# Final RMS norm tail: part of the token range summed into PSUM columns, rooted on GpSimd and spread back by an identity matmul

A Trainium2 kernel in Tile, reviewed for correctness before it was run.

## The reference

~~~python
import jax, jax.numpy as jnp
from jax import lax
import numpy as np
D_MODEL = 2048
BATCH = 1
SEQ = 256
DEPTH = 1
DEC_BATCH = 1
DEC_SEQ = 64
PAST_LEN = 256
CHUNK = 64
Q_BLOCK = 128
SB_HEAD_DIM = 128
SB_HEADS = D_MODEL // 256
SB_WIDTH = SB_HEADS * SB_HEAD_DIM
SGU_GROUP_DIM = 128
SGU_GROUPS = D_MODEL // 256
SGU_WIDTH = SGU_GROUPS * SGU_GROUP_DIM
SGU_LEN = 128
D_FF = -(-8 * D_MODEL // (3 * 256)) * 256
IN_COLS = 3 * SB_WIDTH + 2 * SGU_WIDTH + 2 * D_MODEL
EPS = 1e-6
kernel_name = "stickbreak_sgu_hybrid_stream_step"
def rmsnorm(x, g):
    x32 = x.astype(jnp.float32)
    y = x32 * lax.rsqrt(jnp.mean(x32 * x32, axis=-1, keepdims=True) + EPS)
    return (y * g.astype(jnp.float32)).astype(x.dtype)
def stick_breaking_block(q_blk, q_pos, k, v, k_pos):
    z = jnp.einsum('bqhd,bkhd->bhqk', q_blk.astype(jnp.float32), k.astype(jnp.float32)) * (SB_HEAD_DIM ** -0.5)
    mask = k_pos[None, :] < q_pos[:, None]
    log_beta = jax.nn.log_sigmoid(z)
    log_stay = jnp.where(mask, jax.nn.log_sigmoid(-z), 0.0)
    log_rest = lax.cumsum(log_stay, axis=3, reverse=True) - log_stay
    w = jnp.where(mask, jnp.exp(log_beta + log_rest), 0.0)
    o = jnp.einsum('bhqk,bkhd->bqhd', w, v.astype(jnp.float32))
    return o.astype(q_blk.dtype)
def stick_breaking_prompt(q, k, v):
    B, S = q.shape[0], q.shape[1]
    nb = S // Q_BLOCK
    pos = jnp.arange(S)
    qb = q.reshape(B, nb, Q_BLOCK, SB_HEADS, SB_HEAD_DIM).transpose(1, 0, 2, 3, 4)
    pb = pos.reshape(nb, Q_BLOCK)
    out = lax.map(lambda a: stick_breaking_block(a[0], a[1], k, v, pos), (qb, pb))
    return out.transpose(1, 0, 2, 3, 4).reshape(B, S, SB_HEADS, SB_HEAD_DIM)
def stick_breaking_sample(q, k_new, v_new, cache_k_l, cache_v_l):
    past = cache_k_l.shape[1]
    t = q.shape[1]
    k = jnp.concatenate([cache_k_l, k_new], axis=1)
    v = jnp.concatenate([cache_v_l, v_new], axis=1)
    return stick_breaking_block(q, past + jnp.arange(t), k, v, jnp.arange(past + t))
def spatial_gate(u, vn, w_s, b_s):
    B, T = vn.shape[0], vn.shape[1]
    L = min(T, SGU_LEN)
    nb = T // L
    c = jnp.arange(L) // CHUNK
    mask = c[None, :] <= c[:, None]
    w = jnp.where(mask, w_s[:, :L, :L], 0.0)
    vg = vn.reshape(B, nb, L, SGU_GROUPS, SGU_GROUP_DIM)
    s = jnp.einsum('gts,bnsgc->bntgc', w, vg) + b_s[:, :L].T[None, None, :, :, None]
    return u * s.reshape(B, T, SGU_WIDTH)
def layer(x, l, cache_k, cache_v, norm_mix, w_in, b_gate, sgu_norm, w_spatial, b_spatial,
          w_branch_a, w_branch_b, w_out, norm_ffn, w_gate_up, w_down):
    B, T = x.shape[0], x.shape[1]
    xn = rmsnorm(x, norm_mix[l])
    proj = xn @ w_in[l]
    q, k, v, u, vs, g = jnp.split(proj, [SB_WIDTH, 2 * SB_WIDTH, 3 * SB_WIDTH,
                                         3 * SB_WIDTH + SGU_WIDTH, 3 * SB_WIDTH + 2 * SGU_WIDTH], axis=-1)
    q = q.reshape(B, T, SB_HEADS, SB_HEAD_DIM)
    k = k.reshape(B, T, SB_HEADS, SB_HEAD_DIM)
    v = v.reshape(B, T, SB_HEADS, SB_HEAD_DIM)
    if cache_k is None:
        a = stick_breaking_prompt(q, k, v)
    else:
        a = stick_breaking_sample(q, k, v, cache_k[l], cache_v[l])
    a = a.reshape(B, T, SB_WIDTH)
    u = jax.nn.gelu(u)
    vs = rmsnorm(jax.nn.gelu(vs), sgu_norm[l])
    bb = spatial_gate(u, vs, w_spatial[l], b_spatial[l])
    gates = jax.nn.sigmoid(g + b_gate[l])
    g_a, g_b = gates[..., :D_MODEL], gates[..., D_MODEL:]
    merged = g_a * (a @ w_branch_a[l]) + g_b * (bb @ w_branch_b[l])
    h = x + merged @ w_out[l]
    hn = rmsnorm(h, norm_ffn[l])
    gu = hn @ w_gate_up[l]
    h = h + (jax.nn.silu(gu[..., :D_FF]) * gu[..., D_FF:]) @ w_down[l]
    return h, k, v, vs
def trunk(x, cache_k, cache_v, norm_mix, w_in, b_gate, sgu_norm, w_spatial, b_spatial,
          w_branch_a, w_branch_b, w_out, norm_ffn, w_gate_up, w_down, norm_final):
    ks, vs_list, svs = [], [], []
    for l in range(DEPTH):
        x, k, v, sv = layer(x, l, cache_k, cache_v, norm_mix, w_in, b_gate, sgu_norm, w_spatial,
                            b_spatial, w_branch_a, w_branch_b, w_out, norm_ffn, w_gate_up, w_down)
        ks.append(k)
        vs_list.append(v)
        svs.append(sv)
    return rmsnorm(x, norm_final), jnp.stack(ks), jnp.stack(vs_list), jnp.stack(svs)
def setup_inputs(seed: int = 0) -> dict:
    key = jax.random.key(seed)
    ks = jax.random.split(key, 20)
    f32 = jnp.float32
    n = lambda k, shape, s: (jax.random.normal(k, shape, f32) * s)
    return {
        "x_prompt": n(ks[0], (BATCH, SEQ, D_MODEL), 1.0),
        "x_sample": n(ks[1], (DEC_BATCH, DEC_SEQ, D_MODEL), 1.0),
        "cache_k": n(ks[2], (DEPTH, DEC_BATCH, PAST_LEN, SB_HEADS, SB_HEAD_DIM), 1.0),
        "cache_v": n(ks[3], (DEPTH, DEC_BATCH, PAST_LEN, SB_HEADS, SB_HEAD_DIM), 1.0),
        "norm_mix": 1.0 + n(ks[4], (DEPTH, D_MODEL), 0.02),
        "w_in": n(ks[5], (DEPTH, D_MODEL, IN_COLS), D_MODEL ** -0.5),
        "b_gate": n(ks[6], (DEPTH, 2 * D_MODEL), 0.02),
        "sgu_norm": 1.0 + n(ks[7], (DEPTH, SGU_WIDTH), 0.02),
        "w_spatial": n(ks[8], (DEPTH, SGU_GROUPS, SGU_LEN, SGU_LEN), SGU_LEN ** -0.5),
        "b_spatial": 1.0 + n(ks[9], (DEPTH, SGU_GROUPS, SGU_LEN), 0.1),
        "w_branch_a": n(ks[10], (DEPTH, SB_WIDTH, D_MODEL), SB_WIDTH ** -0.5),
        "w_branch_b": n(ks[11], (DEPTH, SGU_WIDTH, D_MODEL), SGU_WIDTH ** -0.5),
        "w_out": n(ks[12], (DEPTH, D_MODEL, D_MODEL), D_MODEL ** -0.5),
        "norm_ffn": 1.0 + n(ks[13], (DEPTH, D_MODEL), 0.02),
        "w_gate_up": n(ks[14], (DEPTH, D_MODEL, 2 * D_FF), D_MODEL ** -0.5),
        "w_down": n(ks[15], (DEPTH, D_FF, D_MODEL), D_FF ** -0.5),
        "norm_final": 1.0 + n(ks[16], (D_MODEL,), 0.02),
    }
def reference(x_prompt, x_sample, cache_k, cache_v, norm_mix, w_in, b_gate, sgu_norm, w_spatial,
              b_spatial, w_branch_a, w_branch_b, w_out, norm_ffn, w_gate_up, w_down, norm_final):
    y_prompt, k_prompt, v_prompt, _ = trunk(
        x_prompt, None, None, norm_mix, w_in, b_gate, sgu_norm, w_spatial, b_spatial,
        w_branch_a, w_branch_b, w_out, norm_ffn, w_gate_up, w_down, norm_final)
    y_sample, k_sample, v_sample, sgu_v_sample = trunk(
        x_sample, cache_k, cache_v, norm_mix, w_in, b_gate, sgu_norm, w_spatial, b_spatial,
        w_branch_a, w_branch_b, w_out, norm_ffn, w_gate_up, w_down, norm_final)
    return (y_prompt, y_sample, k_prompt, v_prompt, k_sample, v_sample, sgu_v_sample)
_drawn_inputs = setup_inputs
def setup_inputs(seed=0):
    import zlib
    import numpy as np
    out = dict(_drawn_inputs(seed))
    spreads = {}
    factors = {'norm_mix': 2.743, 'b_gate': 8.0, 'sgu_norm': 2.84, 'norm_ffn': 4.174, 'norm_final': 2.903}
    for name, (base, spread) in spreads.items():
        noise = np.random.default_rng([zlib.crc32(name.encode()), seed]).standard_normal(out[name].shape)
        drawn = base * np.exp(spread * noise) if base else spread * noise
        out[name] = __import__('jax').numpy.asarray(drawn.astype(out[name].dtype))
    for name, factor in factors.items():
        out[name] = (out[name] * factor).astype(out[name].dtype)
    return out
~~~

## The kernel before

This version passed the check below.

~~~python
from contextlib import ExitStack
import concourse.bass as bass
import concourse.tile as tile
from concourse import mybir
from concourse._compat import with_exitstack
F32 = mybir.dt.float32
F32R = mybir.dt.float32r
AF = mybir.ActivationFunctionType
ALU = mybir.AluOpType
P = 128
TP = 256
TS = 64
T = TP + TS
D = 2048
KD = D // P
H = 8
HALF = 8
FF = 5632
KF = FF // P
SLICES = ((0, 16), (16, 16), (32, 12))
PAST = 256
EPS = 1e-6
NEG = -1.0e30
QSCALE = 128.0 ** -0.5
WARM = 10
START_BUFS = 8
@with_exitstack
def stream_step(ctx: ExitStack, tc: tile.TileContext, xT, w_in, w_a, w_b, w_out, w_gu, w_down,
                gains, ws_t, bs, ck_t, cv, y_t, k_t, v_t, sv_t):
    nc = tc.nc
    pool = lambda name, bufs=1, **kw: ctx.enter_context(tc.tile_pool(name=name, bufs=bufs, **kw))
    const = pool("const")
    wraw = pool("wraw", 3)
    wsplit = pool("wsplit", 4)
    big = pool("big")
    tmp = pool("tmp", 2)
    psum = pool("psum", space=bass.MemoryType.PSUM)
    def acc():
        return psum.tile([P, 512], F32, tag="acc", bufs=3, name="acc")
    def aux():
        return psum.tile([P, 512], F32, tag="aux", bufs=4, name="aux")
    def aux1():
        return psum.tile([P, 512], F32, tag="aux1", bufs=1, name="aux1")
    state = {"tick": 0}
    later: dict[int, list] = {}
    def at(tick, fn, *a):
        assert tick > state["tick"], (tick, state["tick"])
        later.setdefault(tick, []).append((fn, a))
    def tick():
        state["tick"] += 1
        for fn, a in later.pop(state["tick"], ()):
            fn(*a)
    def weights(src, n, view=lambda t: t):
        raw = wraw.tile([P, HALF * P], F32, tag="raw", name="raw")
        d = nc.sync.dma_start(out=view(raw[:, : n * P]), in_=src)
        if state["tick"] < 4:
            tc.keep_in_program_order(d)
        wh = wsplit.tile([P, HALF * P], F32R, tag="wh", name="wh")
        wl = wsplit.tile([P, HALF * P], F32R, tag="wl", name="wl")
        nc.scalar.copy(out=wh[:, : n * P], in_=raw[:, : n * P])
        nc.vector.tensor_tensor(out=wl[:, : n * P], in0=raw[:, : n * P],
                                in1=wh[:, : n * P].bitcast(F32), op=ALU.subtract)
        return wh, wl
    def product(ps, w, j, x, first, last):
        wh, wl = w
        a, b = wh[:, j * P : (j + 1) * P], wl[:, j * P : (j + 1) * P]
        nc.tensor.matmul(ps[:, :T], a, x[0], start=first, stop=False)
        nc.tensor.matmul(ps[:, :T], a, x[1], start=False, stop=False)
        nc.tensor.matmul(ps[:, :T], b, x[0], start=False, stop=last)
    def block(src, act):
        ps = acc()
        nk = len(act)
        for k0 in range(0, nk, HALF):
            n = min(HALF, nk - k0)
            w = weights(src[:, k0 * P : (k0 + n) * P], n)
            for j in range(n):
                product(ps, w, j, act[k0 + j], k0 + j == 0, k0 + j == nk - 1)
            tick()
        return ps[:, :T]
    def slot(tag):
        return big.tile([P, T], F32R, tag=tag, bufs=32, name=tag)
    def pair(name):
        return big.tile([P, 2 * T], F32, tag="D", bufs=8, name=name)
    def halves(n, name):
        out, both = [], []
        for i in range(n):
            if i % 2 == 0:
                t = pair(name)
                both.append(t)
            out.append(t[:, i % 2 * T : (i % 2 + 1) * T])
        return out, both
    def split(tag, src):
        hi, lo = slot(tag), slot(tag)
        nc.scalar.copy(out=hi, in_=src)
        nc.vector.tensor_tensor(out=lo, in0=src, in1=hi.bitcast(F32), op=ALU.subtract)
        return hi, lo
    def gained(tag, src, gain):
        hi, lo = slot(tag), slot(tag)
        nc.scalar.activation(out=hi, in_=src, func=AF.Copy, scale=gain)
        nc.vector.scalar_tensor_tensor(out=lo, in0=src, scalar=gain, in1=hi.bitcast(F32),
                                       op0=ALU.mult, op1=ALU.subtract)
        return hi, lo
    def t320(tag, bufs=2, dt=F32):
        return tmp.tile([P, T], dt, tag=tag, bufs=bufs, name=tag)
    const.tile([P, 72], F32, name="margin")
    mones = const.tile([P, P], F32, name="mones")
    tc.keep_in_program_order(nc.gpsimd.memset(mones, -1.0))
    gain = const.tile([P, 88], F32, name="gain")
    nc.scalar.dma_start(out=gain, in_=gains)
    g_mix, g_ffn, g_fin = gain[:, 0:16], gain[:, 16:32], gain[:, 32:48]
    g_sgu, b_gate = gain[:, 48:56], gain[:, 56:88]
    eps_t = const.tile([P, 1], F32, name="eps_t")
    nc.gpsimd.memset(eps_t, EPS)
    mhalf = const.tile([P, T // 32], F32, name="mhalf")
    nc.gpsimd.memset(mhalf, -0.5)
    warm = const.tile([P, 1], F32, name="warm")
    nc.scalar.activation(out=warm, in_=eps_t, func=AF.Square)
    class Norm:
        def __init__(self, name, total, width):
            self.name, self.width = name, width
            self.total, self.part, self.turned = total, t320("ev"), t320("bb")
        def fold(self, n):
            src = self.total if n == 64 else self.part
            dst = self.part if n == 64 else self.turned
            nc.scalar.copy(out=dst[0:n], in_=src[n : 2 * n])
            return lambda: nc.vector.tensor_tensor(out=dst[0:n], in0=src[0:n], in1=dst[0:n], op=ALU.add)
        def root(self):
            c = t320("ev")
            nc.vector.transpose(out=c[0:32], in_=self.turned[0:32])
            ms, col = (const.tile([P, T // 32], F32, tag=t, name=t) for t in ("ms", "root"))
            nc.vector.tensor_reduce(out=ms[0:32], in_=c[0:32].rearrange("t (b p) -> t b p", p=32),
                                    axis=mybir.AxisListType.X, op=ALU.add)
            nc.vector.tensor_scalar(out=ms[0:32], in0=ms[0:32], scalar1=1.0 / self.width, scalar2=EPS,
                                    op0=ALU.mult, op1=ALU.add)
            nc.gpsimd.tensor_tensor(out=col[0:32], in0=ms[0:32], in1=mhalf[0:32], op=ALU.pow)
            self.col = col
        def spread(self):
            for q in range(32, P, 32):
                tc.keep_in_program_order(nc.scalar.copy(out=self.col[q : q + 32], in_=self.col[0:32]))
            r = const.tile([P, T], F32, tag="rms", bufs=2, name=self.name)
            tc.keep_in_program_order(nc.vector.transpose(
                out=r, in_=self.col.unsqueeze(2).broadcast_to([P, T // 32, 32])))
            return r
    def norm(name, total, width):
        r = Norm(name, total, width)
        r.fold(64)()
        r.fold(32)()
        r.root()
        return r
    class Squares:
        def __init__(self, name):
            self.total = const.tile([P, T], F32, tag="total", bufs=2, name=name)
            self.n = 0
        def add(self, src, engine=None):
            if self.n == 0:
                nc.scalar.activation(out=self.total, in_=src, func=AF.Square)
            else:
                sq = t320("sq", 1)
                nc.scalar.activation(out=sq, in_=src, func=AF.Square)
                (engine or nc.gpsimd).tensor_tensor(out=self.total, in0=self.total, in1=sq, op=ALU.add)
            self.n += 1
    w_qkv = w_in[0 : 3 * H].rearrange("(b h) p k -> b p h k", h=H)
    xs = []
    first = [[acc(), acc()], [aux(), aux()], [aux(), aux()]]
    totx = const.tile([P, T], F32, tag="total", bufs=2, name="totx")
    xp = [pair("x") for _ in range(KD // 2)]
    dummy = aux1()
    unit = nc.const_aps.tensor(1.0, [P, P], F32)
    for _ in range(WARM):
        nc.tensor.matmul(dummy[:, :P], unit, unit, start=True, stop=True)
    def load_x(c, n):
        nc.sync.dma_start(out=xp[c // 2].rearrange("p (c t) -> p c t", c=2)[:, c % 2 : c % 2 + n, :],
                          in_=xT[:, c : c + n, :])
    def load_w(b, c, n):
        raw = spool.tile([P, HALF * P], F32, tag="raw0", bufs=START_BUFS, name="raw0")
        nc.sync.dma_start(out=raw[:, : 2 * n * P].rearrange("p (h k) -> p h k", h=2),
                          in_=w_qkv[b, :, 0:2, c * P : (c + n) * P])
        return raw
    def split_w(raw, n, chunks=None):
        w = ws[-1] if chunks and chunks.start else tuple(
            wsplit.tile([P, HALF * P], F32R, tag=t, name=t) for t in ("wh", "wl"))
        r, h, l = (t[:, : 2 * n * P].rearrange("p (h k) -> p h k", h=2) for t in (raw, *w))
        if chunks:
            r, h, l = (t[:, :, chunks.start * P : chunks.stop * P] for t in (r, h, l))
        nc.scalar.copy(out=h, in_=r)
        nc.vector.tensor_tensor(out=l, in0=r, in1=h.bitcast(F32), op=ALU.subtract)
        return w
    def use_w(b, wh, wl, c, n):
        for w, parts, last in ((wh, (0, 1), False), (wl, (0,), True)):
            for j in range(n):
                for h in range(2):
                    for i in parts:
                        nc.tensor.matmul(first[b][h][:, :T], w[:, (h * n + j) * P : (h * n + j + 1) * P],
                                         xs[c + j][i], start=not last and c + j + i == 0,
                                         stop=last and c + j == KD - 1)
    def x_split(c, n):
        for m in range(c, c + n):
            xs.append(gained("A", xp[m // 2][:, m % 2 * T : (m % 2 + 1) * T], g_mix[:, m : m + 1]))
    def squares(c, n):
        for x in xp[c // 2 : (c + n) // 2]:
            if x is xp[0]:
                nc.scalar.activation(out=sqx, in_=x, func=AF.Square)
            else:
                s = spool.tile([P, 2 * T], F32, tag="xx", bufs=1, name="xx")
                nc.scalar.activation(out=s, in_=x, func=AF.Square)
                nc.vector.tensor_tensor(out=sqx, in0=sqx, in1=s, op=ALU.add)
    ENGINES = {mybir.EngineType.SP, mybir.EngineType.Activation, mybir.EngineType.DVE, mybir.EngineType.PE}
    got = {}
    STEPS = ((0, 2), (2, 2), (4, 4), (8, 4), (12, 4))
    with tc.tile_pool(name="start", bufs=1) as spool, tc.manual_schedule(engines=ENGINES):
        sqx = spool.tile([P, 2 * T], F32, name="sqx")
        load_x(0, 2)
        raws = {(0, 0): load_w(0, 0, 2)}
        for b, c in ((1, 0), (2, 0)):
            raws[b, c] = load_w(b, c, 2)
        for i, (c, n) in enumerate(STEPS[1:], 1):
            for m in range(c, c + n, 2):
                load_x(m, 2)
            if c == 8:
                load_x(12, 2)
                load_x(14, 2)
            for b in range(3):
                raws[b, c] = load_w(b, c, n)
            if c == 8:
                break
        for b in range(3):
            raws[b, 12] = load_w(b, 12, 4)
        for c, n in STEPS:
            ws = []
            if c == 0:
                x_split(0, 1)
                ws.append(split_w(raws[0, 0], n, slice(0, 1)))
                x_split(1, 1)
                split_w(raws[0, 0], n, slice(1, 2))
            else:
                x_split(c, n)
                ws.append(split_w(raws[0, c], n))
            if c == 12:
                squares(12, 4)
                nc.vector.tensor_tensor(out=totx, in0=sqx[:, :T], in1=sqx[:, T:], op=ALU.add)
                rx = Norm("rx", totx, D)
            for b, k in ((1, 64), (2, 32)):
                add = rx.fold(k) if c == 12 else lambda: None
                ws.append(split_w(raws[b, c], n))
                add()
            for b in range(3):
                use_w(b, *ws[b], c, n)
            if c in (2, 4, 8):
                squares(0 if c == 2 else c, 4)
            if c == 12:
                rx.root()
    attn = {}
    att_ctx = ExitStack()
    apool = att_ctx.enter_context(tc.tile_pool(name="attn", bufs=1))
    wst = apool.tile([P, H, P], F32, name="wst")
    bsb = apool.tile([P, H, P], F32, name="bsb")
    wso = apool.tile([P, H // 2, P], F32, name="wso")
    nc.gpsimd.memset(wso, 0.0)
    def gate_load():
        tc.keep_in_program_order(nc.sync.dma_start(out=wst.rearrange("p g t -> p (g t)"), in_=ws_t))
        nc.gpsimd.memset(wst[64:128, :, 0:64], 0.0)
        by_pair = ws_t.rearrange("p (g j t) -> j p g t", j=2, t=P)
        for j in range(2):
            r = slice(j * TS, (j + 1) * TS)
            nc.gpsimd.dma_start(out=wso[r, :, r], in_=by_pair[j, 0:TS, :, 0:TS])
    def bias_load():
        tc.keep_in_program_order(
            nc.sync.dma_start(out=bsb.rearrange("p g t -> p (g t)"), in_=bs.to_broadcast([P, H * P])))
    Z, KT = 384, T + PAST
    mdiag = apool.tile([P, P], F32, name="mdiag")
    nc.gpsimd.memset(mdiag, 0.0)
    nc.gpsimd.affine_select(out=mdiag, in_=mdiag, pattern=[[-1, P]], base=0, channel_multiplier=1,
                            compare_op=ALU.is_gt, fill=NEG)
    mown = apool.tile([P, TS], F32, name="mown")
    wown = apool.tile([P, P], F32, name="wown")
    nc.gpsimd.memset(wown, 0.0)
    ROWS = (slice(0, TS), slice(TS, P))
    for r in ROWS:
        nc.gpsimd.tensor_copy(mown[r, :], mdiag[r, r])
    def att_new(p):
        attn[p] = {"q": apool.tile([P, 2, T], F32, tag="q", bufs=2, name="q"),
                   "k": apool.tile([P, 2, KT], F32, tag="k", bufs=2, name="k"),
                   "v": apool.tile([P, 2, T], F32, tag="v", bufs=2, name="v")}
    U16 = mybir.dt.uint16
    def planes(name, n):
        return pair(name)[:, 0:n].bitcast(U16).rearrange("p (w n) -> p w n", w=2)
    def apart(to, src):
        nc.scalar.copy(out=to, in_=src.bitcast(U16).rearrange("p (n w) -> p w n", w=2))
    def turn(src):
        to = planes("turned", src.shape[2])
        flat = lambda t: t.rearrange("p w n -> p (w n)")
        tc.keep_in_program_order(nc.sync.dma_start(
            out=flat(to).rearrange("p (b r) -> p b r", r=P), in_=flat(src), transpose=True))
        return to
    def together(to, src):
        nc.vector.tensor_copy(to.bitcast(U16).rearrange("p (n w) -> p w n", w=2), src)
    def att_keys(p):
        tc.keep_in_program_order(nc.sync.dma_start(
            out=attn[p]["k"][:, :, T:KT],
            in_=ck_t[:, 2 * p * PAST : (2 * p + 2) * PAST].rearrange("p (h t) -> p h t", h=2)))
    def att_rows(p):
        cvt = attn[p]["cv"] = apool.tile([P, 2, 2, P], F32, tag="cv", name="cv")
        tc.keep_in_program_order(nc.sync.dma_start(out=cvt.rearrange("p i h d -> p i (h d)"),
                                                   in_=cv[:, :, 2 * p * P : (2 * p + 2) * P]))
    def parts(src, engine=None):
        n = src.free_size()
        hi, lo = (slot("B")[:, 0:n] for _ in range(2))
        view = lambda t: t.rearrange("p (j d) -> p j d", j=src.shape[1]) if len(src.shape) == 3 else t
        nc.scalar.copy(out=view(hi), in_=src)
        (engine or nc.vector).tensor_tensor(out=view(lo), in0=src, in1=view(hi.bitcast(F32)), op=ALU.subtract)
        return hi, lo
    THREE = ((0, 0), (0, 1), (1, 0))
    def att_parts(p):
        s = attn[p]
        s["qp"] = parts(s["q"][:, :, P:TP])
        s["kp"] = [parts(s["k"][:, j, 0:TP]) for j in range(2)]
        own = s["qs"] = slot("B")[:, 0 : 4 * TS].rearrange("p (j w t) -> p j w t", j=2, w=2)
        new = s["q"][:, :, TP:T]
        nc.scalar.copy(out=own[:, :, 0], in_=new)
        nc.vector.tensor_tensor(out=own[:, :, 1], in0=new, in1=own[:, :, 0].bitcast(F32), op=ALU.subtract)
    def att_past(p):
        s = attn[p]
        s["ks"] = [parts(s["k"][:, j, TP:KT], nc.gpsimd if p or j == 0 else nc.vector) for j in range(2)]
    def att_scores(p):
        s = attn[p]
        q, k, qp = s["q"], s["k"], s["qp"]
        za, zs = (aux(), aux()), (aux(), aux())
        for j in range(2):
            nc.tensor.matmul(za[j][:, 0:P], q[:, j, 0:P], k[:, j, 0:P], start=True, stop=True)
            for a, b in THREE:
                nc.tensor.matmul(za[j][:, P:Z], qp[a][:, j * P : (j + 1) * P], s["kp"][j][b], start=a + b == 0, stop=a == 1)
        for j in range(2):
            for b in range(2):
                nc.tensor.matmul(zs[j][:, 0 : KT - TP], s["qs"][:, j].rearrange("p w t -> p (w t)"), s["ks"][j][b],
                                 start=b == 0, stop=b == 1)
        z = s["z"] = pair("z0"), pair("z1")[:, 0 : Z + TS]
        for j in range(2):
            diag = [t[:, 0:Z].rearrange("p (i t) -> p i t", i=3)[:, 0:3:2, :] for t in (z[j], za[j])]
            nc.vector.tensor_tensor(out=diag[0], in0=diag[1], in1=mdiag.unsqueeze(1).broadcast_to([P, 2, P]), op=ALU.add)
            nc.vector.tensor_copy(z[j][:, P : 2 * P], za[j][:, P : 2 * P])
        low = t320("mg", 1)
        for j, r in enumerate(ROWS):
            nc.scalar.copy(out=low[r, :], in_=zs[j][ROWS[1 - j], 0:T])
        for j, r in enumerate(ROWS):
            nc.vector.tensor_tensor(out=z[0][r, Z:], in0=zs[j][r, TS : TS + PAST], in1=low[r, TS:], op=ALU.add)
            nc.vector.tensor_tensor(out=z[1][r, Z:], in0=zs[j][r, 0:TS], in1=low[r, 0:TS], op=ALU.add)
        nc.vector.tensor_tensor(out=z[1][:, Z:], in0=z[1][:, Z:], in1=mown, op=ALU.add)
        if p == 0:
            tc.keep_in_program_order(nc.scalar.preload_act_table_set("natural_log_exp_and_others"))
        es = []
        for zz in z:
            e = pair("e")[:, : zz.shape[1]]
            nc.scalar.activation(out=e, in_=zz, func=AF.Abs)
            nc.scalar.activation(out=e, in_=e, func=AF.Exp, scale=-1.0)
            nc.scalar.activation(out=e, in_=e, func=AF.Ln, bias=1.0)
            nc.vector.scalar_tensor_tensor(out=e, in0=zz, scalar=0.0, in1=e, op0=ALU.max, op1=ALU.add)
            es.append(e)
        for j, lo, hi, begin in ((0, 0, P, 0.0), (0, P, Z, 0.0), (1, 0, P, 0.0), (1, P, Z, 0.0),
                                 (1, Z, Z + TS, 0.0), (0, Z, Z + PAST, es[1][:, Z : Z + 1])):
            back = es[j][:, lo:hi][:, ::-1]
            nc.vector.tensor_tensor_scan(out=back, data0=unit[:, 0:1].broadcast_to([P, hi - lo]), data1=back,
                                         initial=begin, op0=ALU.mult, op1=ALU.add)
        for zz, e in zip(z, es):
            nc.vector.tensor_tensor(out=zz, in0=zz, in1=e, op=ALU.subtract)
        nc.scalar.activation(out=z[0], in_=z[0], func=AF.Exp)
        nc.scalar.activation(out=z[1][:, 0:Z], in_=z[1][:, 0:Z], func=AF.Exp)
        for r in ROWS:
            nc.scalar.activation(out=wown[r, r], in_=z[1][r, Z:], func=AF.Exp)
        y = s["wp"] = planes("wp0", 5 * P), planes("wp1", 4 * P)
        apart(y[0], z[0])
        apart(y[1][:, :, 0:Z], z[1][:, 0:Z])
        apart(y[1][:, :, Z:], wown)
    def att_turn(p, what):
        s = attn[p]
        s[what] = [turn(t) for t in ((s["vp"],) if what == "vt" else s["wp"])]
    def att_join(p, what):
        s = attn[p]
        t = s[what]
        if what == "vt":
            av = s["av"] = apool.tile([P, 5 * P], F32, tag="av", name="av")
            together(av, t[0])
            s["ap"] = parts(av[:, 0 : 4 * P].rearrange("p (j d) -> p j d", j=2)[:, :, 0:P])
        else:
            wt = s["wt"] = apool.tile([P, 9 * P], F32, tag="wt", name="wt")
            together(wt[:, 0 : 5 * P], t[0])
            together(wt[:, 5 * P :], t[1])
            s["tp"] = [parts(wt[:, j * 5 * P : j * 5 * P + TP]) for j in range(2)]
    def att_out(p):
        s = attn.pop(p)
        wt, av, cvt = s["wt"], s["av"], s["cv"]
        po = aux1(), aux()
        mm = lambda out, a, b, first, last: nc.tensor.matmul(out, a, b, start=first, stop=last, skip_group_check=True)
        mm(po[0][:, TP : TP + P], av[:, 4 * P :], wt[:, 8 * P :], True, False)
        for j, r in enumerate(ROWS):
            for i in range(2):
                lo = Z + i * P + j * TS
                mm(po[0][:, TP + j * TS : TP + (j + 1) * TS], cvt[:, i, j, :], wt[:, lo : lo + TS], False, i == 1)
        for j in range(2):
            w = wt[:, j * 5 * P : j * 5 * P + Z]
            for a, b in THREE:
                mm(po[j][:, 0:TP], s["ap"][a][:, j * P : (j + 1) * P], s["tp"][j][b], a + b == 0, False)
            mm(po[j][:, P:TP], av[:, (2 * j + 1) * P : (2 * j + 2) * P], w[:, TP:], False, True)
        aT[2 * p] = split("B", po[0][:, 0:T])
        hi, lo = aT[2 * p + 1] = slot("B"), slot("B")
        for r, src in ((slice(0, TP), po[1][:, 0:TP]), (slice(TP, T), po[0][:, T : T + TS])):
            nc.scalar.copy(out=hi[:, r], in_=src)
            nc.vector.tensor_tensor(out=lo[:, r], in0=src, in1=hi[:, r].bitcast(F32), op=ALU.subtract)
    aT: dict[int, tuple] = {}
    def head_out(name, ps, h):
        s = attn[h // 2]
        o = s[name][:, h % 2, 0:T]
        if name == "q":
            nc.vector.scalar_tensor_tensor(out=o, in0=ps, scalar=QSCALE, in1=got["rx"],
                                           op0=ALU.mult, op1=ALU.mult)
        else:
            nc.vector.tensor_tensor(out=o, in0=ps, in1=got["rx"], op=ALU.mult)
            nc.gpsimd.dma_start(out=(k_t if name == "k" else v_t)[h], in_=o)
        if name == "v":
            j = h % 2
            if j == 0:
                s["vp"] = planes("vp", 5 * P)
            apart(s["vp"][:, :, j * TP : (j + 1) * TP], o[:, 0:TP])
            apart(s["vp"][:, :, 4 * P + j * TS : 4 * P + (j + 1) * TS], o[:, TP:T])
    def first_out():
        got["rx"] = rx.spread()
        for name, b in (("q", 0), ("k", 1), ("v", 2)):
            for h in range(2):
                head_out(name, first[b][h][:, :T], h)
    def attend(p, now):
        at(now + 2, att_scores, p)
        at(now + 5, att_turn, p, "vt")
        at(now + 11, att_rows, p)
        at(now + 8, att_join, p, "vt")
        at(now + 12, att_turn, p, "wt")
        at(now + 14, att_join, p, "wt")
        at(now + 16, att_out, p)
    att_new(0)
    at(state["tick"] + 1, first_out)
    at(state["tick"] + 2, att_parts, 0)
    at(state["tick"] + 2, att_keys, 0)
    at(state["tick"] + 3, att_past, 0)
    attend(0, state["tick"] + 2)
    at(state["tick"] + 14, gate_load)
    at(state["tick"] + 16, bias_load)
    for h in range(2, H):
        if h % 2 == 0:
            att_new(h // 2)
            at(state["tick"] + 6, att_keys, h // 2)
            at(state["tick"] + 9, att_past, h // 2)
        for name, b in (("k", 1), ("q", 0), ("v", 2)):
            head_out(name, block(w_in[b * H + h], xs), h)
        if h % 2:
            att_parts(h // 2)
            attend(h // 2, state["tick"])
    sq = Squares("sq_v")
    vs, _ = halves(H, "vs")
    for g in range(H):
        ps = block(w_in[4 * H + g], xs)
        t = t320("ev")
        nc.vector.tensor_tensor(out=t, in0=ps, in1=got["rx"], op=ALU.mult)
        nc.scalar.activation(out=vs[g], in_=t, func=AF.Gelu_apprx_tanh)
        sq.add(vs[g])
    nv = norm("rv", sq.total, H * P)
    us, _ = halves(H, "us")
    bT: dict[int, tuple] = {}
    vplane, vturned, vnat = {}, {}, {}
    def sgu_norm():
        got["rv"] = nv.spread()
    def sgu_gain(p):
        own = apool.tile([P, 2, T], F32, tag="q", bufs=2, name="vown")[:, 0, 0:P]
        for j in range(2):
            g = 2 * p + j
            for out, r in ((vs[g][:, 0:TP], slice(0, TP)), (own[:, j * TS : (j + 1) * TS], slice(TP, T))):
                nc.vector.scalar_tensor_tensor(out=out, in0=vs[g][:, r], scalar=g_sgu[:, g : g + 1],
                                               in1=got["rv"][:, r], op0=ALU.mult, op1=ALU.mult)
            nc.gpsimd.dma_start(out=sv_t[g], in_=own[:, j * TS : (j + 1) * TS])
        y = vplane[p] = planes("vsp", 5 * P)
        for j in range(2):
            apart(y[:, :, j * TP : (j + 1) * TP], vs[2 * p + j][:, 0:TP])
        apart(y[:, :, 4 * P :], own)
    def sgu_turn(p):
        vturned[p] = turn(vplane.pop(p))
    def sgu_join(p):
        t = apool.tile([P, 5 * P], F32, tag="av", name="vsn") if p % 2 else apool.tile([P, 9 * P], F32, tag="wt", name="vsn")
        together(t[:, 0 : 5 * P], vturned.pop(p))
        vnat[p] = t[:, 0 : 5 * P].rearrange("p (i d) -> p i d", i=5)
    def sgu_mix(p):
        vn = vnat.pop(p)
        pg = [aux(), aux()]
        nc.tensor.matmul(pg[0][:, 256:384], vn[:, 4], wso[:, p], start=True, stop=True)
        for i in range(4):
            nc.tensor.matmul(pg[i // 2][:, i % 2 * P : (i % 2 + 1) * P], vn[:, i], wst[:, 2 * p + i // 2, :],
                             start=True, stop=True)
        for j in range(2):
            g = 2 * p + j
            b = t320("bb")
            nc.vector.tensor_tensor(out=b[:, 0:TP].rearrange("p (i t) -> p i t", i=2),
                                    in0=pg[j][:, 0:TP].rearrange("p (i t) -> p i t", i=2),
                                    in1=bsb[:, g : g + 1, :].broadcast_to([P, 2, P]), op=ALU.add)
            nc.vector.tensor_tensor(out=b[:, TP:T], in0=pg[0][:, TP + j * TS : TP + (j + 1) * TS],
                                    in1=bsb[:, g, 0:TS], op=ALU.add)
            nc.vector.tensor_tensor(out=b, in0=b, in1=us[g], op=ALU.mult)
            bT[g] = split("B", b)
    base = state["tick"]
    at(base + 1, sgu_norm)
    for p, mix in enumerate((9, 11, 14, 18)):
        at(base + 1 + 3 * p, sgu_gain, p)
        at(base + 6 + 3 * p, sgu_turn, p)
        at(base + (8, 10, 13, 16)[p], sgu_join, p)
        at(base + mix, sgu_mix, p)
    for g in range(H):
        ps = block(w_in[3 * H + g], xs)
        t = t320("ev")
        nc.vector.tensor_tensor(out=t, in0=ps, in1=got["rx"], op=ALU.mult)
        nc.scalar.activation(out=us[g], in_=t, func=AF.Gelu_apprx_tanh)
    mctx = ExitStack()
    merged = []
    for m in range(KD):
        gate = []
        for i in range(2):
            ps = block(w_in[5 * H + i * KD + m], xs)
            t = t320("ev")
            nc.vector.tensor_tensor(out=t, in0=ps, in1=got["rx"], op=ALU.mult)
            gt = t320(f"gate{i}", 1)
            nc.scalar.activation(out=gt, in_=t, func=AF.Sigmoid, bias=b_gate[:, i * KD + m : i * KD + m + 1])
            gate.append(gt)
        if m == 0:
            att_ctx.close()
            mpool = mctx.enter_context(tc.tile_pool(name="merged", bufs=1))
        ps = block(w_a[m], [aT[h] for h in range(H)])
        t = t320("mg", 1)
        nc.vector.tensor_tensor(out=t, in0=ps, in1=gate[0], op=ALU.mult)
        ps = block(w_b[m], [bT[g] for g in range(H)])
        nc.vector.tensor_tensor(out=gate[1], in0=ps, in1=gate[1], op=ALU.mult)
        nc.vector.tensor_tensor(out=t, in0=t, in1=gate[1], op=ALU.add)
        hi = mpool.tile([P, T], F32R, tag="C", bufs=32, name="mh")
        lo = mpool.tile([P, T], F32R, tag="C", bufs=32, name="ml")
        nc.scalar.copy(out=hi, in_=t)
        nc.vector.tensor_tensor(out=lo, in0=t, in1=hi.bitcast(F32), op=ALU.subtract)
        merged.append((hi, lo))
    (hs, ypair), hg = halves(KD, "h"), []
    sq = Squares("sq_h")
    for m in range(KD):
        x = t320("xr")
        tc.keep_in_program_order(nc.sync.dma_start(out=x, in_=xT[:, m, :]))
        ps = block(w_out[m], merged)
        nc.vector.tensor_tensor(out=hs[m], in0=ps, in1=x, op=ALU.add)
        hg.append(gained("A", hs[m], g_ffn[:, m : m + 1]))
        sq.add(hs[m], nc.vector if m == KD - 1 else None)
    mctx.close()
    nh = norm("rh", sq.total, D)
    at(state["tick"] + 2, lambda: got.update(rh=nh.spread()))
    sqf = Squares("sq_f")
    last = const.tile([P, T], F32, name="last")
    PIECES = (slice(0, P), slice(P, T))
    keep = tc.keep_in_program_order
    for s0, n in SLICES:
        act = []
        pend = []
        def finish(pg, pu):
            t = t320("ev")
            nc.vector.tensor_tensor(out=t, in0=pg, in1=got["rh"], op=ALU.mult)
            nc.scalar.activation(out=t, in_=t, func=AF.Silu)
            u = t320("bb")
            nc.vector.tensor_tensor(out=u, in0=pu, in1=got["rh"], op=ALU.mult)
            nc.vector.tensor_tensor(out=u, in0=u, in1=t, op=ALU.mult)
            act.append(split("B", u))
        for j in range(s0, s0 + n):
            pg = block(w_gu[j], hg)
            pu = block(w_gu[KF + j], hg)
            finish(pg, pu)
        if s0 + n == KF:
            keep(nc.scalar.preload_act_table_set("abs_reciprocal_sqrt_and_small"))
        for m in range(KD):
            ps = block(w_down[m][:, s0 * P : (s0 + n) * P], act)
            if s0 + n == KF and m == KD - 1:
                for i, r in enumerate(PIECES):
                    h = hs[m][:, r]
                    keep(nc.vector.tensor_tensor(out=h, in0=ps[:, r], in1=h, op=ALU.add))
                    if i == 0:
                        keep(nc.vector.tensor_tensor(out=last[:, r], in0=h, in1=h, op=ALU.mult))
                    else:
                        keep(nc.scalar.activation(out=last[:, r], in_=h, func=AF.Square))
            else:
                nc.vector.tensor_tensor(out=hs[m], in0=ps, in1=hs[m], op=ALU.add)
            if s0 + n < KF:
                continue
            if m < KD - 1:
                sqf.add(hs[m], nc.vector)
                if m == 0:
                    nc.vector.tensor_scalar(out=sqf.total, in0=sqf.total, scalar1=EPS * D / P, scalar2=None, op0=ALU.add)
                keep(nc.vector.tensor_scalar(out=hs[m], in0=hs[m], scalar1=g_fin[:, m : m + 1], scalar2=None,
                                             op0=ALU.mult))
    sums = aux1(), aux()
    for i, t in enumerate((sqf.total, last)):
        for ps, r in zip(sums, PIECES):
            keep(nc.tensor.matmul(ps[:, r], mones, t[:, r], start=i == 0, stop=i == 1))
    keep(nc.vector.tensor_scalar(out=hs[KD - 1], in0=hs[KD - 1], scalar1=g_fin[:, KD - 1 : KD], scalar2=None,
                                 op0=ALU.mult))
    rf, root, half = const.tile([P, T], F32, tag="rms", bufs=2, name="rf"), t320("ev"), t320("bb")
    inner, outer = PIECES
    for ps, r in zip(sums, PIECES):
        keep(nc.scalar.activation(out=root[:, r], in_=ps[:, r], func=AF.Abs_reciprocal_sqrt, scale=-1.0 / D))
    keep(nc.scalar.activation(out=half[:, outer], in_=root[:, outer], func=AF.Square, scale=(0.5 / D) ** 0.5))
    e, x = half[:, inner], root[:, inner]
    keep(nc.vector.scalar_tensor_tensor(out=e, in0=sums[0][:, inner], scalar=0.5 / D, in1=x, op0=ALU.mult, op1=ALU.mult))
    keep(nc.vector.tensor_tensor(out=e, in0=e, in1=x, op=ALU.mult))
    def factor(r):
        keep(nc.vector.scalar_tensor_tensor(out=rf[:, r], in0=half[:, r], scalar=1.5, in1=root[:, r],
                                            op0=ALU.add, op1=ALU.mult))
    queues = [nc.sync, nc.scalar]
    def scaled(c, n, t):
        y = ypair[c // 2].rearrange("p (c t) -> p c t", c=2)[:, c % 2 : c % 2 + n, t]
        keep(nc.vector.tensor_tensor(out=y, in0=y, in1=rf[:, t].unsqueeze(1).broadcast_to([P, n, t.stop - t.start]),
                                     op=ALU.mult))
        keep(queues[0].dma_start(out=y_t[:, c : c + n, t], in_=y))
        queues.reverse()
    EARLY = 4
    for r in PIECES:
        if r is outer:
            keep(nc.vector.tensor_tensor(out=half[:, r], in0=half[:, r], in1=sums[1][:, r], op=ALU.mult))
        factor(r)
        for c in range(0, EARLY, 2):
            scaled(c, 2, r)
    for c in range(EARLY, KD, 2):
        scaled(c, 2, slice(0, T))
def _blocks(w):
    k, c = w.shape
    return w.reshape(k // P, P, c // P, P).transpose(2, 1, 0, 3).reshape(c // P, P, k)
def _columns(v):
    return v.reshape(-1, P).T
def kernel(**inputs):
    import numpy as np
    import concourse.bacc as bacc
    from concourse.bass_utils import run_bass_kernel_spmd
    a = {k: np.asarray(v) for k, v in inputs.items()}
    x = np.concatenate([a["x_prompt"][0], a["x_sample"][0]], axis=0)
    arrays = {
        "xT": x.T.reshape(KD, P, T).transpose(1, 0, 2),
        "w_in": _blocks(a["w_in"][0]),
        "w_a": _blocks(a["w_branch_a"][0]),
        "w_b": _blocks(a["w_branch_b"][0]),
        "w_out": _blocks(a["w_out"][0]),
        "w_gu": _blocks(a["w_gate_up"][0]),
        "w_down": _blocks(a["w_down"][0]),
        "gains": np.concatenate([_columns(a[n].reshape(-1)) for n in
                                 ("norm_mix", "norm_ffn", "norm_final", "sgu_norm", "b_gate")], axis=1),
        "ws_t": a["w_spatial"][0].transpose(2, 0, 1).reshape(P, H * P),
        "bs": a["b_spatial"][0].reshape(1, H * P),
        "ck_t": a["cache_k"][0, 0].transpose(2, 1, 0).reshape(P, H * PAST),
        "cv": a["cache_v"][0, 0].reshape(2, P, H * P).transpose(1, 0, 2),
    }
    arrays = {n: np.ascontiguousarray(v) for n, v in arrays.items()}
    outs = {"y_t": (P, KD, T), "k_t": (H, P, T), "v_t": (H, P, T), "sv_t": (H, P, TS)}
    nc = bacc.Bacc("TRN2", target_bir_lowering=False, num_devices=1)
    args = [nc.dram_tensor(n, v.shape, F32, kind="ExternalInput").ap() for n, v in arrays.items()]
    args += [nc.dram_tensor(n, s, F32, kind="ExternalOutput").ap() for n, s in outs.items()]
    with tile.TileContext(nc) as tc:
        stream_step(tc, *args)
    r = run_bass_kernel_spmd(nc, [arrays], core_ids=[0]).results[0]
    def rows(t):
        return np.ascontiguousarray(t.transpose(2, 0, 1))
    y, k, v, sv = rows(r["y_t"].transpose(1, 0, 2)), rows(r["k_t"]), rows(r["v_t"]), rows(r["sv_t"])
    return (
        y[:TP].reshape(1, TP, D), y[TP:].reshape(1, TS, D),
        k[:TP].reshape(1, 1, TP, H, P), v[:TP].reshape(1, 1, TP, H, P),
        k[TP:].reshape(1, 1, TS, H, P), v[TP:].reshape(1, 1, TS, H, P),
        sv.reshape(1, 1, TS, H * P),
    )
~~~

## The change

The tail after the last down projection should take fewer long steps. Tokens 0 to 127 keep the broadcast sum in PSUM, with the reciprocal square root table and one Newton step. Tokens 128 to 319 are summed as columns, one token per partition, so that their roots become a single two-column power on GpSimd. A matmul of the broadcast column against an identity then spreads those roots over all partitions, and the first output chunks read them straight from PSUM.

~~~diff
--- before.py
+++ after.py
@@ -1,8 +1,9 @@
 from contextlib import ExitStack
 import concourse.bass as bass
 import concourse.tile as tile
 from concourse import mybir
+from concourse.masks import make_identity
 from concourse._compat import with_exitstack
 F32 = mybir.dt.float32
 F32R = mybir.dt.float32r
 AF = mybir.ActivationFunctionType
@@ -114,8 +115,10 @@
     mhalf = const.tile([P, T // 32], F32, name="mhalf")
     nc.gpsimd.memset(mhalf, -0.5)
     warm = const.tile([P, 1], F32, name="warm")
     nc.scalar.activation(out=warm, in_=eps_t, func=AF.Square)
+    ident = const.tile([P, P], F32, name="ident")
+    make_identity(nc, ident)
     class Norm:
         def __init__(self, name, total, width):
             self.name, self.width = name, width
             self.total, self.part, self.turned = total, t320("ev"), t320("bb")
@@ -590,41 +593,47 @@
                 if m == 0:
                     nc.vector.tensor_scalar(out=sqf.total, in0=sqf.total, scalar1=EPS * D / P, scalar2=None, op0=ALU.add)
                 keep(nc.vector.tensor_scalar(out=hs[m], in0=hs[m], scalar1=g_fin[:, m : m + 1], scalar2=None,
                                              op0=ALU.mult))
-    sums = aux1(), aux()
+    inner, outer = PIECES
+    COLS = (slice(P, TP), slice(TP, T))
+    ps, cols = aux1(), aux()
+    zero = nc.const_aps.tensor(0.0, [P, 1], F32)
+    keep(nc.tensor.matmul(cols[:, 1:2], mones, zero, start=True, stop=False, skip_group_check=True))
     for i, t in enumerate((sqf.total, last)):
-        for ps, r in zip(sums, PIECES):
-            keep(nc.tensor.matmul(ps[:, r], mones, t[:, r], start=i == 0, stop=i == 1))
+        keep(nc.tensor.matmul(ps[:, inner], mones, t[:, inner], start=i == 0, stop=i == 1))
+        for c, r in enumerate(COLS):
+            keep(nc.tensor.matmul(cols[0 : r.stop - r.start, c : c + 1], t[:, r], mones[:, 0:1], start=False,
+                                  stop=i == 1, skip_group_check=True))
     keep(nc.vector.tensor_scalar(out=hs[KD - 1], in0=hs[KD - 1], scalar1=g_fin[:, KD - 1 : KD], scalar2=None,
                                  op0=ALU.mult))
     rf, root, half = const.tile([P, T], F32, tag="rms", bufs=2, name="rf"), t320("ev"), t320("bb")
-    inner, outer = PIECES
-    for ps, r in zip(sums, PIECES):
-        keep(nc.scalar.activation(out=root[:, r], in_=ps[:, r], func=AF.Abs_reciprocal_sqrt, scale=-1.0 / D))
-    keep(nc.scalar.activation(out=half[:, outer], in_=root[:, outer], func=AF.Square, scale=(0.5 / D) ** 0.5))
-    e, x = half[:, inner], root[:, inner]
-    keep(nc.vector.scalar_tensor_tensor(out=e, in0=sums[0][:, inner], scalar=0.5 / D, in1=x, op0=ALU.mult, op1=ALU.mult))
-    keep(nc.vector.tensor_tensor(out=e, in0=e, in1=x, op=ALU.mult))
-    def factor(r):
-        keep(nc.vector.scalar_tensor_tensor(out=rf[:, r], in0=half[:, r], scalar=1.5, in1=root[:, r],
-                                            op0=ALU.add, op1=ALU.mult))
+    ms, col = (const.tile([P, T // 32], F32, tag=t, name=t) for t in ("ms", "root"))
+    x, e = root[:, inner], half[:, inner]
+    keep(nc.scalar.activation(out=x, in_=ps[:, inner], func=AF.Abs_reciprocal_sqrt, scale=-1.0 / D))
+    keep(nc.scalar.activation(out=e, in_=x, func=AF.Square, scale=(0.5 / D) ** 0.5))
+    keep(nc.scalar.activation(out=ms[:, 0:2], in_=cols[:, 0:2], func=AF.Copy, scale=-1.0 / D))
+    keep(nc.gpsimd.tensor_tensor(out=col[:, 0:2], in0=ms[:, 0:2], in1=mhalf[:, 0:2], op=ALU.pow))
+    far = aux()
+    for c, r in enumerate(COLS):
+        keep(nc.tensor.matmul(far[:, r], col[:, c : c + 1].to_broadcast([P, P]), ident[:, 0 : r.stop - r.start],
+                              start=c == 0, stop=c == 1, skip_group_check=True))
+    keep(nc.scalar.copy(out=rf[:, outer], in_=far[:, outer]))
+    keep(nc.vector.tensor_tensor(out=e, in0=e, in1=ps[:, inner], op=ALU.mult))
+    keep(nc.vector.scalar_tensor_tensor(out=rf[:, inner], in0=e, scalar=1.5, in1=x, op0=ALU.add, op1=ALU.mult))
     queues = [nc.sync, nc.scalar]
-    def scaled(c, n, t):
+    def scaled(c, n, t, f):
         y = ypair[c // 2].rearrange("p (c t) -> p c t", c=2)[:, c % 2 : c % 2 + n, t]
-        keep(nc.vector.tensor_tensor(out=y, in0=y, in1=rf[:, t].unsqueeze(1).broadcast_to([P, n, t.stop - t.start]),
+        keep(nc.vector.tensor_tensor(out=y, in0=y, in1=f[:, t].unsqueeze(1).broadcast_to([P, n, t.stop - t.start]),
                                      op=ALU.mult))
         keep(queues[0].dma_start(out=y_t[:, c : c + n, t], in_=y))
         queues.reverse()
     EARLY = 4
-    for r in PIECES:
-        if r is outer:
-            keep(nc.vector.tensor_tensor(out=half[:, r], in0=half[:, r], in1=sums[1][:, r], op=ALU.mult))
-        factor(r)
+    for r, f in ((inner, rf), (outer, far)):
         for c in range(0, EARLY, 2):
-            scaled(c, 2, r)
+            scaled(c, 2, r, f)
     for c in range(EARLY, KD, 2):
-        scaled(c, 2, slice(0, T))
+        scaled(c, 2, slice(0, T), rf)
 def _blocks(w):
     k, c = w.shape
     return w.reshape(k // P, P, c // P, P).transpose(2, 1, 0, 3).reshape(c // P, P, k)
 def _columns(v):
~~~

## The check

The check is the build for the chip, then a run in the instruction-level simulator with its race detector on. The run must end, and the outputs must be finite and agree with the reference within bounds. The ways it can end:

A. it passes
B. a data race: two accesses to the same memory (SBUF, PSUM or DRAM) that nothing orders, a PSUM bank conflict among them
C. a semaphore race: a wait that different increments can meet, or an increment or clear that is not ordered with a wait and can change what the wait sees
D. deadlock or hang: instructions wait on each other for ever, whether the build finds the cycle, the simulator stops, or the run times out
E. NaN or inf turns up in an output or on the way
F. wrong values: finite, but they differ from the reference by more than the check allows
G. a read of memory that was never written or still holds another tile's data, or an access out of bounds
H. the build refuses the kernel: no space, an operand or instruction that the hardware rules do not allow, or a check of the builder such as low-precision accumulation
I. the chip stops the program with an error

## The review, before the run

**Least trusted: column 1 of `cols`, partitions 64 to 127.**
`COLS` is `(slice(P, TP), slice(TP, T))`, so column 0 holds 128 tokens and column 1 holds 64. `matmul(cols[:, 1:2], mones, zero, start=True, ...)` fills all of column 1 with zero. The two later matmuls add the sample sums only on `cols[0 : r.stop - r.start, c : c + 1]`, which is `cols[0:64, 1:2]`. Partitions 64 to 127 of column 1 therefore stay zero (possibly minus zero).

The next steps cover all 128 partitions:
- `nc.scalar.activation(out=ms[:, 0:2], in_=cols[:, 0:2], func=AF.Copy, scale=-1.0 / D)` gives zero there. It adds no epsilon. EPS entered only through `sqf.total`, which reaches those rows through no matmul.
- `nc.gpsimd.tensor_tensor(out=col[:, 0:2], ..., op=ALU.pow)` with exponent -0.5 gives 0 to the power -0.5, which is inf, in `col[64:128, 1]`.
- The spreading matmul for `c == 1` uses `col[:, 1:2].to_broadcast([P, P])` against `ident[:, 0:64]` and contracts over all 128 partitions. Rows 64 to 127 of that identity slice are zero. Each output is a finite root plus 64 terms of inf × 0, so every element of `far[:, 256:320]` is NaN.

`nc.scalar.copy(out=rf[:, outer], in_=far[:, outer])` carries the NaN into `rf`, and `scaled` multiplies it into `y`. All of `y_sample` would be NaN. No later line masks it. Limiting the contraction to 64 partitions, or seeding with a nonzero value, would avoid it.

**PSUM written-bits: safe.**
- The seeding matmul clears the bits of the whole bank and sets column 1. The Trainium skill's PSUM page says that a matmul without the first flag overwrites where the bit is clear and adds where it is set.
- Column 0 is therefore overwritten at `i == 0` and accumulated at `i == 1`. Column 1 accumulates onto zero.
- In `far`, the `c == 0` matmul clears the bank, and `c == 1` lands on clear bits in disjoint columns.
- `ps[:, inner]` is in another bank with a normal start and stop.

**PSUM slots: safe.** Three `acc`, four `aux` and one `aux1` make eight banks. `cols` and `far` take two of the four `aux` slots.

**Uninitialised reads: safe.** Both columns of `cols` are written on all partitions before ScalarE reads `0:2`. Only `ms[:, 0:2]` and `col[:, 0:2]` are used.

**Ordering: safe.**
- Tile sees every tile access here, so semaphores follow from the data.
- The kept order (PE sums, ScalarE, GpSimd power, PE spread, ScalarE copy, VectorE products) has no cycle.
- ScalarE and VectorE both read `far`, and Tile serialises accesses of one bank.
- GpSimd touches only SBUF (`ms`, `mhalf`, `col`).

**Operands: safe.**
- A zero-step stationary operand already occurs with `unit`.
- `scaled` gives VectorE one PSUM input and one SBUF input.
- `cols[0:64]` starts at partition 0.

**SBUF space.** `ident` adds 512 bytes per partition. The constant, weight, big and temporary tiles come to about 168.6 kB, and the merged pool adds 40,960 bytes. That is about 209.5 kB against about 212,800 bytes usable, so it should fit with about 3 kB left.

**Numerics elsewhere: sound.**
- The inner path computes `e = 0.5/D * x^2`, multiplies by the negative sum and adds 1.5, which is a correct Newton step.
- Column 0 takes an ordinary power of a positive mean, and its spread is `col[n, 0]` at output column n.

Chances: A 6%, B 2%, C 1%, D 1%, E 83%, F 2%, G 2%, H 3%, I 0%.

Forecast: E.

## The result

The version produced NaN or inf.

~~~text
NonfiniteError: root_16595 has 8192 nonfinite elements, 50%
~~~

## The repair

A later version passed the same check. Against the failing version:

~~~diff
--- before.py
+++ after.py
@@ -116,6 +116,8 @@
     nc.gpsimd.memset(mhalf, -0.5)
     warm = const.tile([P, 1], F32, name="warm")
     nc.scalar.activation(out=warm, in_=eps_t, func=AF.Square)
+    tiny = const.tile([P, 1], F32, name="tiny")
+    nc.gpsimd.memset(tiny, 1e-20)
     ident = const.tile([P, P], F32, name="ident")
     make_identity(nc, ident)
     class Norm:
@@ -597,8 +599,7 @@
     inner, outer = PIECES
     COLS = (slice(P, TP), slice(TP, T))
     ps, cols = aux1(), aux()
-    zero = nc.const_aps.tensor(0.0, [P, 1], F32)
-    keep(nc.tensor.matmul(cols[:, 1:2], mones, zero, start=True, stop=False, skip_group_check=True))
+    keep(nc.tensor.matmul(cols[:, 1:2], mones, tiny, start=True, stop=False, skip_group_check=True))
     for i, t in enumerate((sqf.total, last)):
         keep(nc.tensor.matmul(ps[:, inner], mones, t[:, inner], start=i == 0, stop=i == 1))
         for c, r in enumerate(COLS):
~~~

## Which parts matter

Each of these was run through the same check:

- only the part of the repair at lines 119 to 119 (from `ident = const.tile([P, P], F32, name="ident")`) of the failing version: produced NaN or inf, as before

## Why

The fault is the seed of column 1 of `cols`: `zero = nc.const_aps.tensor(0.0, [P, 1], F32)`, used in `keep(nc.tensor.matmul(cols[:, 1:2], mones, zero, start=True, stop=False, skip_group_check=True))`. It writes zero, of either sign, to all 128 partitions of that column.

The sums then reach only part of it. The second entry of `COLS` is `slice(TP, T)`, which is 64 tokens, so the two accumulating matmuls write `cols[0:64, 1:2]`. Partitions 64 to 127 stay at zero. The epsilon does not reach them either, because it sits in `sqf.total` and arrives only through those matmuls.

The following steps cover every partition:
- The Copy with `scale=-1.0 / D` leaves zero in `ms[64:128, 1]`.
- The GpSimd power with exponent -0.5 makes inf of it in `col[64:128, 1]`.
- The spreading matmul with `c == 1` takes `col[:, c : c + 1].to_broadcast([P, P])` as its stationary operand.

The message fits that operand exactly. `col` is the tile named `root`. Broadcast, it has 128 × 128 = 16384 elements, and the 64 bad partitions give 64 × 128 = 8192, which is 50%.

Other accesses to tiles of that name do not fit. The power's output `col[:, 0:2]` has 256 elements, with 64 bad. The broadcast in `Norm.spread` has 128 × 10 × 32 = 40960. With `c == 0` every row carries a real sum. So the report most likely belongs to the operand of the `c == 1` matmul, before any NaN was seen in `far` or in an output.

The repair replaces `zero` by `tiny`, a column of 1e-20. The seed becomes 128 × (-1) × 1e-20 = -1.28e-18. Scaled by -1/2048 it is about 6.25e-22, and its power is about 4e10. That is finite, and the identity's zeros in rows 64 to 127 cancel it.

The real sums have a magnitude of at least about EPS × D = 2.05e-3, so the seed is lost in fp32 rounding there. This cures the arithmetic. The unused rows are still computed and contracted, but they add exactly nothing.

The changed seeding matmul is the line that decides. The tile `tiny` and its memset are only its supply: run alone they gave NaN or inf as before. The matmul line could not be run alone, since it names `tiny`.

Another repair would shorten the contraction for `c == 1` to partitions 0 to 63 of `col` and `ident`. It is not run, and whether the tool would object to inf left unread in `col` is not settled. What `y_sample` would have held in the failing version is not shown either.

## On a chip

If the chip's power of zero to -0.5 is inf and its matmul follows IEEE rules for inf × 0, all 64 sample tokens would come out as NaN. That rests on the code and ordinary arithmetic; no page states either behaviour of the hardware, and nothing was run on a chip.

## The review in hindsight

The forecast of E was right. The deciding step was comparing the extent of the seed with that of the sums: "Partitions 64 to 127 of column 1 therefore stay zero". The review then followed those rows through the scale, the power and the identity matmul, and noted that epsilon does not reach them.

It traced the consequence to NaN in `y_sample`. The 8192 of 16384 elements point to an earlier stop, at the inf in the matmul's operand.

One remedy was stated too loosely: "seeding with a nonzero value". The sign matters. `mones` and `scale=-1.0 / D` each flip it, so a positive value in the seeding operand reaches the power as a positive number, while a negative value there would ask for the root of a negative number (not run). The size matters too, since the seed is also added into the live partitions 0 to 63 of column 1.

## What to carry to other kernels

When a column holds fewer live partitions than the instructions after it process, work out the padding rows through every nonlinear step. Zero is not a neutral filler before a reciprocal or a negative power. By IEEE arithmetic, zeros in an identity do not mask inf in the other operand of a plain matmul such as the spreading one, so there the padding must be finite or left out of the contraction. A count in a finiteness message, divided by the shapes of the operands, can show which access was caught.
